# Two gated retention and convolution layers, then neighbourhood attention with context

A Trainium2 kernel in raw Bass, and a series of changes to it. Each change is traced through the code, then its result is given.

The kernel runs two layers that mix retention, a gated short convolution and a feed-forward, then one attention stage over neighbouring and context keys with a second feed-forward. Weights pass through four slots: ScalarE rounds each block to a high part, GpSimd forms the low part, and `product` sums three high/low matmuls into a PSUM bank. VectorE and ScalarE take the banks out, and VectorE uses `split` to make high and low tiles for the next matmuls. Counting semaphores such as `w_lo_ready`, `jobs_done`, `bank_free` and `tiles_ready` order the engines, and `fence()` drains VectorE between its own dependent instructions. Buffers sit at fixed SBUF offsets that later stages use again.

## The inputs

The reference program's inputs, by name, type and shape:

~~~text
x: float32 [1, 512, 1024]
positions: int32 [1, 512]
norm_mix: float32 [2, 1024]
w_in: float32 [2, 1024, 8192]
conv_w: float32 [2, 3, 1024]
w_conv_out: float32 [2, 1024, 1024]
ret_norm: float32 [2, 1024]
w_ret_out: float32 [2, 1024, 1024]
w_o: float32 [2, 1024, 1024]
norm_mlp: float32 [2, 1024]
w_up: float32 [2, 1024, 4096]
w_down: float32 [2, 4096, 1024]
norm_final: float32 [1024]
c_2: float32 [1, 1024]
ctx_2: float32 [1, 256, 1024]
c_ctx_2: float32 [1024]
l0_w_mod_2: float32 [1024, 6144]
l0_b_mod_2: float32 [6144]
l0_norm1_2: float32 [1024]
l0_norm2_2: float32 [1024]
l0_na_w_qkv_2: float32 [1024, 3072]
l0_na_q_gain_2: float32 [64]
l0_na_k_gain_2: float32 [64]
l0_na_rpb_2: float32 [16, 15, 31]
l0_na_w_o_2: float32 [1024, 1024]
l0_ffn_w_up_2: float32 [1024, 5632]
l0_ffn_conv_w_2: float32 [3, 2816]
l0_ffn_conv_b_2: float32 [2816]
l0_ffn_w_down_2: float32 [2816, 1024]
l1_w_mod_2: float32 [1024, 6144]
l1_b_mod_2: float32 [6144]
l1_norm1_2: float32 [1024]
l1_norm2_2: float32 [1024]
l1_hy_w_in_2: float32 [1024, 3072]
l1_hy_b_in_2: float32 [3072]
l1_hy_short_w_2: float32 [3, 3072]
l1_hy_short_b_2: float32 [3072]
l1_hy_f_w1_2: float32 [33, 64]
l1_hy_f_b1_2: float32 [64]
l1_hy_f_w2_2: float32 [64, 64]
l1_hy_f_b2_2: float32 [64]
l1_hy_f_w3_2: float32 [64, 64]
l1_hy_f_b3_2: float32 [64]
l1_hy_f_wout_2: float32 [64, 2048]
l1_hy_f_freq_2: float32 [64]
l1_hy_d_bias_2: float32 [1024]
l1_hy_w_out_2: float32 [1024, 1024]
l1_hy_b_out_2: float32 [1024]
l1_ffn_w_up_2: float32 [1024, 5632]
l1_ffn_conv_w_2: float32 [3, 2816]
l1_ffn_conv_b_2: float32 [2816]
l1_ffn_w_down_2: float32 [2816, 1024]
~~~

## The kernel

This version passes the check below. Parts that the changes do not touch are left out, as marked.

~~~python
from contextlib import ExitStack
import numpy as np
import concourse.bass as bass
from concourse import mybir
F32 = mybir.dt.float32
F32R = mybir.dt.float32r
I32 = mybir.dt.int32
ACT = mybir.ActivationFunctionType
ALU = mybir.AluOpType
AX_X = mybir.AxisListType.X
P = 128
D = 1024
DT = D // P
S = 512
DEPTH = 2
EPS = 1e-6
RING = 4
BLK = DT * P
RH, RQK, RV = 4, 128, 256
TOK = S // P
ROPE_BASE = 10000.0
FF = 4 * D
FF_GROUPS = FF // D
QK_JOBS = 2 * RH
V_JOBS = RH * RV // P
G_JOBS = RH * RV // P
PAIR_JOBS = 2 * DT
CONV_JOBS = 3 * DT
O_JOBS = DT
JOB_QK = 0
JOB_V = JOB_QK + QK_JOBS
JOB_G = JOB_V + V_JOBS
JOB_RET = JOB_G + G_JOBS
JOB_CONV = JOB_RET + PAIR_JOBS
JOB_MIX = JOB_CONV + CONV_JOBS
JOB_O = JOB_MIX + PAIR_JOBS
JOB_FF = JOB_O + O_JOBS
FF_GROUP_JOBS = 2 * DT
LAYER_JOBS = JOB_FF + FF_GROUPS * FF_GROUP_JOBS
TILE_H = 0
TILE_QK = TILE_H + DT
TILE_V = TILE_QK + QK_JOBS
TILE_OG = TILE_V + V_JOBS
TILE_BZ = TILE_OG + DT
TILE_MIX = TILE_BZ + DT
TILE_H2 = TILE_MIX + DT
TILE_FF = TILE_H2 + DT
LAYER_TILES = TILE_FF + FF_GROUPS * DT
EV_G = 0
EV_RET = EV_G + G_JOBS
EV_CONV = EV_RET + DT
EV_MIX = EV_CONV + DT
EV_FF = EV_MIX + DT
EV_LAYER = EV_FF + FF_GROUPS * DT
MOD_TILES = 6 * DT
MOD_LAYER = MOD_TILES // DEPTH
MOD_GROUP = MOD_LAYER // FF_GROUPS
MOD_CTX = 2 * DT * MOD_GROUP // MOD_TILES
MOD_REST = MOD_GROUP - MOD_CTX
MOD_GROUPS = MOD_TILES // MOD_GROUP
MOD_ORDER = [t for g in range(MOD_GROUPS) for t in
             [g * MOD_CTX + s for s in range(MOD_CTX)] + [2 * DT + g * MOD_REST + s for s in range(MOD_REST)]]
CTX = 256
GRID_W, GRID_H = 64, S // 64
NH, HD = 16, 64
WIN = 16
CT = CTX // P
QUARTERS = 4
QT_TILES = DT // QUARTERS
QT_HEADS = NH // QUARTERS
KEYS = 256
KEY0 = [0, 64, 192, 256]
KIND = [0, 1, 1, 2]
REAL = [slice(0, 192), slice(0, KEYS), slice(64, KEYS)]
REAL_KEYS = [s.stop - s.start for s in REAL]
MASKS = sum(REAL_KEYS)
MASK_OFF = [0, REAL_KEYS[0], REAL_KEYS[0] + REAL_KEYS[1]]
UNIT_KEYS = KEYS + CTX
BIAS_LEN = 3 * UNIT_KEYS
REACH_COLS = 32
REACH = REACH_COLS * GRID_H
TOEPLITZ_OFF = [REACH - 192, 0, 0]
V_STARTS = [0, 64, 192, 320, 384]
VA, VB, VC, VD, VE, VX0, VX1 = range(7)
V_COLS = QT_TILES * P
CHUNK_COLS = [[KEYS, KEYS + P, 64, 0], [KEYS, KEYS + P, 0, 128], [KEYS, KEYS + P, 128, 0], [KEYS, KEYS + P, 64, 128]]
SHARED_V = [VB, VD]
OWN_V = [[(VA, slice(0, 64)), (VC, slice(0, P))], [(VC, slice(0, P)), (VE, slice(64, P))]]
QT_JOBS = 3 * QT_TILES
QT_UNITS = QT_HEADS * TOK
ITEMS = 3 * QT_TILES
MASKED = 1e30
BIG = 3e38
# ... lines 94 to 96 left out
ATT_JOB = DEPTH * LAYER_JOBS
ATT_ROUND = ATT_JOB // RING
WO_ROUND = ATT_ROUND + QUARTERS * QT_JOBS // RING
FF2_ROUND = WO_ROUND + DT // RING
ATT_TILE = DEPTH * LAYER_TILES
ATT_EV = DEPTH * EV_LAYER
# ... lines 103 to 105 left out
PAR_RET = PAR_NORM2 + DT
PAR_CONV = PAR_RET + DT
PAR_LAYER = PAR_CONV + 3 * DT
PAR_FINAL = DEPTH * PAR_LAYER
PAR_N1 = PAR_FINAL + DT
PAR_N2 = PAR_N1 + DT
PAR_QG = PAR_N2 + DT
PAR_KG = PAR_QG + 1
PAR_CONV2 = PAR_KG + 1
PAR_CB2 = PAR_CONV2 + 3 * FF2_T
PAR_BMOD = PAR_CB2 + FF2_T
PAR_BCTX = PAR_BMOD + 2 * MOD_TILES
PAR_FREQ = PAR_BCTX + 4 * DT
PAR_COND = PAR_FREQ + 1
PARAMS = -(-(PAR_COND + 2 * DT) // 8) * 8
HALF_PI = float(np.pi / 2)
PI_LOW = 3.1415925
# ... lines 123 to 126 left out
ROUND_MAGIC = 12582912.0
def build(nc, x, ctx_in, weights, mod_weights, params, positions, decay, key_mask, rpb, block_ones, ident, out):
    ROUNDS = weights.shape[0] // RING
    LATE = 4
    ctx = ExitStack()
    with ctx:
        sem = lambda name: ctx.enter_context(nc.semaphore(name))
        KB = 1024
        base = -(-nc.sbuf_base // 64) * 64
        def at(name, offset, shape, dt=F32):
            return nc.alloc_sbuf_tensor_at(name, [P, *shape], dt, offset=base + offset)
        def pair(name, offset):
            return (at(name + "_hi", offset, [DT, S], F32R), at(name + "_lo", offset + 16 * KB, [DT, S], F32R),
                    at(name + "_hi_f", offset, [DT, S]), at(name + "_lo_f", offset + 16 * KB, [DT, S]))
        X = at("X", 0, [DT, S])
# ... lines 142 to 157 left out
        E = at("E", 104 * KB, [4, S])
        ROOT, SUMSQ = 2, 3
        ctx_acc = at("ctx_acc", 106 * KB, [MOD_CTX, P])
        mod_w = at("mod_w", 80 * KB, [MOD_GROUP, BLK])
        ST = at("ST", 112 * KB, [3, 2, S], F32R)
# ... lines 163 to 165 left out
        z_pos = at("z_pos", 124 * KB, [S], I32)
        z = at("z", 48 * KB, [2, S + 4])
        HC_hi = at("HC_hi", 80 * KB, [DT, CTX], F32R)
        HC_lo = at("HC_lo", 88 * KB, [DT, CTX], F32R)
        HC_lo_f = at("HC_lo_f", 88 * KB, [DT, CTX])
        ctx_sb = at("ctx_sb", 96 * KB, [DT, CTX])
        q_hi = at("q_hi", 96 * KB, [QT_TILES, S], F32R)
        q_lo = at("q_lo", 100 * KB, [QT_TILES, S], F32R)
        q_lo_f = at("q_lo_f", 100 * KB, [QT_TILES, S])
        k_hi = at("k_hi", 104 * KB, [QT_TILES * (S + CTX) + S - CTX], F32R)
        k_lo = at("k_lo", 110 * KB, [QT_TILES * (S + CTX) + S - CTX], F32R)
        k_lo_f = at("k_lo_f", 110 * KB, [QT_TILES * (S + CTX) + S - CTX])
        v_sb = at("v_sb", 116 * KB, [7, V_COLS])
        prob = at("prob", 123 * KB, [3, S])
        pt = at("pt", 129 * KB, [2, 4, 2, P])
        head_root = at("head_root", 129 * KB, [2, S])
        toeplitz = at("toeplitz", 138 * KB, [2, REACH])
        mask_sb = at("mask_sb", 140 * KB, [MASKS])
        block_sb = at("block_sb", 140 * KB + 4 * MASKS, [P])
        ident_sb = at("ident_sb", 141 * KB + 4 * MASKS, [P])
        bias = at("bias", 192 * KB, [2, BIAS_LEN])
        ctx_sq = at("ctx_sq", 116 * KB, [DT, CTX])
        ctx_sum = at("ctx_sum", 135 * KB, [CTX])
        ctx_root = at("ctx_root", 136 * KB, [CTX])
        gated = at("gated", 112 * KB, [2, S + 2])
        conv = at("conv", 120 * KB, [2, S])
        gains = at("gains", 204 * KB + 4 * PARAMS + 512 + 8 * MOD_TILES + 128, [3 * DT + 8])
        stat = at("stat", 204 * KB + 4 * PARAMS + 512 + 8 * MOD_TILES + 256, [12])
        MIN, SUM, INV, IDLE = 0, 3, 6, 9
        SCORE_BANKS, TURN_BANKS = (4, 5, 0), (6, 7, 1)
        ps = ctx.enter_context(nc.psum_tensor("ps", [P, 8, 512], F32))
        NORM_BANK, MOD_BANK, O_BANK = 4, 5, 6
        w_loaded = [sem(f"w_loaded{q}") for q in range(RING)]
        w_hi_ready = sem("w_hi_ready")
        w_lo_ready = sem("w_lo_ready")
        jobs_done = sem("jobs_done")
        bank_free = sem("bank_free")
        tiles_ready = sem("tiles_ready")
        v_banks = sem("v_banks")
        ev_ready = sem("ev_ready")
        ss_ready = sem("ss_ready")
        ms_ready = sem("ms_ready")
        rt_ready = sem("rt_ready")
        sc_ready = sem("sc_ready")
        st_ready = sem("st_ready")
        pv_done = sem("pv_done")
        o_copied = sem("o_copied")
        var_ready = sem("var_ready")
# ... lines 214 to 263 left out
        def _(pool):
            def low(n, q):
                pool.wait_ge(w_hi_ready, n + 1)
                nc.gpsimd.tensor_tensor(w_lo[:, q, :], w_raw[:, q, :], w_hi[:, q, :].bitcast(F32),
                                        ALU.subtract).then_inc(w_lo_ready, 1)
            def low_rounds(first, last):
                with pool.Fori(first, last) as i:
                    for q in range(RING):
                        low(i * RING + q, q)
            low_rounds(0, ATT_ROUND)
            pool.wait_ge(late_loaded, 16 * LATE)
            with pool.Fori(0, QUARTERS // 2) as b:
                for half in range(2):
                    for s in range(QT_JOBS):
                        low(b * (2 * QT_JOBS) + (ATT_JOB + half * QT_JOBS + s), (half * QT_JOBS + s) % RING)
                    for hh in range(QT_HEADS):
# ... lines 280 to 283 left out
                        for kind in range(3):
# ... lines 285 to 287 left out
                            last = nc.gpsimd.tensor_tensor(
                                bias[:, side, o:o + n], mask_sb[:, MASK_OFF[kind]:MASK_OFF[kind] + n],
                                toeplitz[:, side, t:t + n], ALU.subtract)
                        last.then_inc(bias_ready, 1)
            low_rounds(WO_ROUND, ROUNDS)
        @block.tensor
        def _(pe):
            def product(dst, w, xs, start, stop):
                for a, (l, r) in enumerate(((0, 0), (0, 1), (1, 0))):
                    mm = nc.tensor.matmul(dst, w[l], xs[r], start=start and a == 0, stop=stop and a == 2)
                return mm
            def job(n, q, hi, lo, tiles, kt=DT):
                pe.wait_ge(w_lo_ready, n + 1)
                pe.wait_ge(bank_free, n + 1)
                for k in range(kt):
                    if tiles is not None:
                        pe.wait_ge(tiles_ready, tiles + (k + 1))
                    mm = product(ps[:, q, :], (w_hi[:, q, k * P:(k + 1) * P], w_lo[:, q, k * P:(k + 1) * P]),
                                 (hi[:, k, :], lo[:, k, :]), k == 0, k == kt - 1)
                mm.then_inc(jobs_done, 1)
            def jobs(n0, count, hi, lo, tiles, kt=DT, before=None):
                with pe.Fori(0, count // RING) as i:
                    for q in range(RING):
                        if before is not None and q == 0:
                            pe.wait_ge(*before)
                        job(n0 + i * RING + q, q, hi, lo, tiles, kt)
            def norm_sum(v):
                pe.wait_ge(ss_ready, v + 1)
                nc.tensor.matmul(ps[:, NORM_BANK, :], ones[:, :], E[:, SUMSQ, :], start=True,
                                 stop=True).then_inc(ms_ready, 1)
            def value_jobs(n0, tiles):
                for i in range(V_JOBS // RING):
                    pe.wait_ge(w_lo_ready, n0 + (i + 1) * RING)
                    for t in range(TOK):
                        n = n0 + i * RING + t
                        pe.wait_ge(bank_free, n + 1)
                        for k in range(DT):
                            mm = product(
                                ps[:, t, :],
                                (H_hi[:, k, t * P:(t + 1) * P], H_lo[:, k, t * P:(t + 1) * P]),
                                [w[:, :, k * P:(k + 1) * P] for w in (w_hi, w_lo)], k == 0, k == DT - 1)
                        if t < TOK - 1:
                            mm.then_inc(v_banks, 1)
                    mm.then_inc(jobs_done, RING)
            def attention(L):
                pe.wait_ge(tiles_ready, L * LAYER_TILES + TILE_OG)
                def scores(u):
                    h, j = divmod(u, TOK)
                    if u >= 2:
                        pe.wait_ge(st_ready, L * 16 + (u - 1))
                    k_tile = slice(j * P, (j + 1) * P)
                    product(ps[:, 4 + u % 2, 0:S - j * P], (A_hi[:, RH + h, k_tile], A_lo[:, RH + h, k_tile]),
                            (A_hi[:, h, j * P:S], A_lo[:, h, j * P:S]), True, True).then_inc(sc_ready, 1)
                def values(u):
                    h, j = divmod(u, TOK)
                    pe.wait_ge(st_ready, L * 16 + (u + 1))
                    if j == 0 and h:
                        pe.wait_ge(o_copied, L * RH + h)
                    n = S - j * P
                    for t in range(2):
                        v = slice((2 * h + t) * P, (2 * h + t + 1) * P)
                        mm = product(ps[:, O_BANK + t, j * P:S], (V_hi[:, j, v], V_lo[:, j, v]),
                                     (ST[:, u % 3, 0, 0:n], ST[:, u % 3, 1, 0:n]), j == 0, j == TOK - 1)
                    mm.then_inc(pv_done, 1)
                def variance(h):
                    pe.wait_ge(o_copied, L * RH + (h + 1))
                    nc.tensor.matmul(ps[:, h, :], ones[:, :], Alf[:, h, :], start=True, stop=False)
                    nc.tensor.matmul(ps[:, h, :], ones[:, :], Alf[:, RH + h, :], start=False,
                                     stop=True).then_inc(var_ready, 1)
                units = RH * TOK
                scores(0)
                for u in range(units):
                    if u + 1 < units:
                        scores(u + 1)
                    values(u)
                    if u % TOK == 1 and u > TOK:
                        variance(u // TOK - 1)
                variance(RH - 1)
            pe.sem_inc(jobs_done, RING)
            pe.sem_inc(bank_free, RING)
            pe.sem_inc(mod_used, 1)
            pe.wait_ge(setup_done, 1)
            with pe.Fori(0, DEPTH) as L:
                n = L * LAYER_JOBS
                tiles = L * LAYER_TILES
                norm_sum(2 * L)
                jobs(n + JOB_QK, QK_JOBS, H_hi, H_lo, tiles + TILE_H)
                value_jobs(n + JOB_V, tiles + TILE_H)
                attention(L)
                jobs(n + JOB_G, G_JOBS, H_hi, H_lo, tiles + TILE_H, before=(dev_ready, L * RH + RH))
                with pe.Fori(0, PAIR_JOBS // RING) as i:
                    for q in range(RING):
                        if q % 2 == 0:
                            job(n + JOB_RET + i * RING + q, q, H_hi, H_lo, tiles + TILE_H)
                        else:
                            job(n + JOB_RET + i * RING + q, q, C_hi, C_lo, tiles + TILE_OG)
                jobs(n + JOB_CONV, CONV_JOBS, H_hi, H_lo, tiles + TILE_H)
# ... lines 385 to 392 left out
                with pe.Fori(0, FF_GROUPS // 2) as g2:
                    for half, (hi, lo) in enumerate(((A_hi, A_lo), (C_hi, C_lo))):
# ... lines 395 to 402 left out
                        for s in range(MOD_CTX):
                            mm = nc.tensor.matmul(ps[:, MOD_BANK, bass.ds((g * MOD_CTX + s + MOD_LAYER) * 2, 2)],
                                                  ctx_acc[:, s, :], ones[:, 0:2], start=True, stop=True)
                        mm.then_inc(mod_used, 1)
            norm_sum(2 * DEPTH)
            norm_sum(2 * DEPTH + 1)
# ... lines 409 to 411 left out
            def quarter(b, half):
                n0 = b * (2 * QT_JOBS) + (ATT_JOB + half * QT_JOBS)
                item0 = b * (2 * ITEMS) + half * ITEMS
                def slot(s):
                    return (half * QT_JOBS + s) % RING
                def head_sums(i):
                    width = CTX if i in (2, 4) else S
                    pe.wait_ge(sq_ready, item0 + (i + 1))
                    if i >= 2:
                        pe.wait_ge(hn_root, item0 + (i - 1))
                    nc.tensor.matmul(ps[:, 4 + i % 2, 0:width], block_sb[:, :], prob[:, i % 2, 0:width],
                                     start=True, stop=True).then_inc(hn_ready, 1)
                def ctx_keys(s, t):
                    q = slot(s)
                    pe.wait_ge(w_lo_ready, n0 + (s + 1))
                    for k in range(DT):
                        pe.wait_ge(hc_ready, k + 1)
                        mm = product(ps[:, 6 + t, 0:CTX],
                                     (w_hi[:, q, k * P:(k + 1) * P], w_lo[:, q, k * P:(k + 1) * P]),
                                     (HC_hi[:, k, :], HC_lo[:, k, :]), k == 0, k == DT - 1)
                    mm.then_inc(kc_mm, 1)
                def values():
                    pe.wait_ge(w_lo_ready, n0 + QT_JOBS)
                    pe.wait_ge(item_ready, item0 + 2)
                    q = slot(2 * QT_TILES)
                    for tile in range(7):
                        if tile == 4:
                            pe.wait_ge(hn_root, item0 + ITEMS)
                            pe.wait_ge(kc_read, (b * 2 + half) * QT_TILES + 2)
                        for k in range(DT):
                            if tile < len(V_STARTS):
# ... lines 443 to 449 left out
                        if tile % 2:
                            mm.then_inc(v_mm, 1)
                    mm.then_inc(jobs_done, 2)
                tiles = ATT_TILE
                job(n0, slot(0), H_hi, H_lo, tiles)
# ... lines 455 to 469 left out
                pe.wait_ge(item_ready, item0 + ITEMS)
                pe.wait_ge(v_ready, (b * 2 + half) * 4 + 4)
                def scores(u):
                    hh, i = divmod(u, TOK)
                    t, rows = hh // 2, slice(HD * (hh % 2), HD * (hh % 2) + HD)
                    qs = (q_hi[rows, t, i * P:(i + 1) * P], q_lo[rows, t, i * P:(i + 1) * P])
                    step = S - KEY0[i]
                    first = t * (S + CTX) + KEY0[i]
                    ks = [x[rows, first:first + 2 * step].rearrange("p (a n) -> p a n", n=step)[:, :, 0:KEYS]
                          for x in (k_hi, k_lo)]
                    product(ps[:, SCORE_BANKS[u % 3], :], qs, ks, True, True).then_inc(s_ready, 1)
                def turn(u):
                    pe.wait_ge(prob_ready, unit0 + (u + 1))
                    for c, at_col in enumerate(CHUNK_COLS[u % TOK]):
                        mm = nc.tensor.transpose(ps[:, TURN_BANKS[u % 3], c * P:(c + 1) * P],
                                                 prob[:, u % 3, at_col:at_col + P], ident_sb[:, :])
                    mm.then_inc(turned, 1)
                def weigh(pair_):
                    hh, side = divmod(pair_, TOK // 2)
# ... lines 489 to 500 left out
                    if side == TOK // 2 - 1:
                        mm.then_inc(o_ready, 1)
                scores(0)
                scores(1)
# ... lines 505 to 525 left out
        def _(act):
# ... lines 527 to 529 left out
            def ahead(r, q):
                s = (q + RING - 1) % RING
                m = r if q == 0 else r + 1
                if isinstance(m, int) and m >= ROUNDS:
                    return
                act.wait_ge(w_loaded[s], (m + 1) * 16)
                act.wait_ge(jobs_done, m * RING + (s + 1))
                nc.scalar.activation(w_hi[:, s, :], w_raw[:, s, :], ACT.Copy).then_inc(w_hi_ready, 1)
            def phase(r0, rounds, epilogue=None, per_body=1):
                with act.Fori(0, rounds // per_body) as i:
                    for s in range(per_body * RING):
                        r, q = r0 + i * per_body + s // RING, s % RING
                        ahead(r, q)
                        if epilogue is not None:
                            epilogue(r, i, s)
            def evacuate(r, q, func, dst):
                act.wait_ge(jobs_done, r * RING + (q + 1 + RING))
                nc.scalar.activation(dst, ps[:, q, :], func).then_inc(ev_ready, 1)
            def gates(dst):
                def epilogue(r, i, s):
                    if s % 2 == 0:
                        evacuate(r, s, ACT.Sigmoid, dst[:, s, :])
                return epilogue
            def root(v):
                act.wait_ge(ms_ready, v + 1)
                nc.scalar.activation(E[:, ROOT, :], ps[:, NORM_BANK, :], ACT.Sqrt, bias=eps[:, :],
                                     scale=1.0 / D).then_inc(rt_ready, 1)
            act.wait_ge(angles_ready, 1)
            nc.scalar.activation(rope[:, 0, :], Cf[:, 4, :], ACT.Sin).then_inc(sines_ready, 1)
            nc.scalar.activation(rope[:, 1, :], Cf[:, 5, :], ACT.Sin).then_inc(sines_ready, 1)
            nc.scalar.activation(cond[:, :, :], par[:, PAR_COND:PAR_COND + 2 * DT], ACT.Sigmoid).then_inc(cond_sig, 1)
            for q in range(RING - 1):
                act.wait_ge(w_loaded[q], 16)
                nc.scalar.activation(w_hi[:, q, :], w_raw[:, q, :], ACT.Copy).then_inc(w_hi_ready, 1)
            with act.Fori(0, DEPTH) as L:
                r = L * (LAYER_JOBS // RING)
                root(2 * L)
                phase(r + JOB_QK // RING, (QK_JOBS + V_JOBS) // RING)
                for h in range(RH):
                    act.wait_ge(pv_done, L * (RH * TOK) + TOK * (h + 1))
                    for t in range(2):
                        nc.scalar.activation(Clf[:, 2 * h + t, :], ps[:, O_BANK + t, :], ACT.Copy)
                        sq = nc.scalar.activation(Alf[:, h + RH * t, :], ps[:, O_BANK + t, :], ACT.Square)
                    sq.then_inc(o_copied, 1)
                    act.wait_ge(var_ready, L * RH + (h + 1))
                    nc.scalar.activation(Af[:, h, :], ps[:, h, :], ACT.Sqrt, bias=eps[:, :],
                                         scale=1.0 / RV).then_inc(dev_ready, 1)
                phase(r + JOB_G // RING, G_JOBS // RING,
                      lambda r, i, s: evacuate(r, s, ACT.Sigmoid, Bf[:, s, :]))
                phase(r + JOB_RET // RING, PAIR_JOBS // RING, gates(Bf))
                def conv_in(r, i, s):
                    if s % 3 == 0:
                        evacuate(r, s % RING, ACT.Copy, Cf[:, s % RING, :])
# ... lines 583 to 586 left out
                with act.Fori(0, FF_GROUPS) as g:
# ... lines 588 to 591 left out
                    phase(rg + DT // RING, DT // RING)
            act.wait_ge(jobs_done, ATT_JOB + RING)
            act.wait_ge(mod_used, DEPTH * FF_GROUPS + 1)
            act.dma_start(ctx_sb[:, :, :], ctx_in).then_inc(late_loaded, 16)
# ... lines 596 to 609 left out
                def place(s):
                    n = half * QT_JOBS + s
                    return r0 + n // RING, n % RING
# ... lines 613 to 625 left out
                def head_roots(i):
                    width = CTX if i in (2, 4) else S
                    act.wait_ge(hn_ready, item0 + (i + 1))
                    if i >= 2:
                        act.wait_ge(item_ready, item0 + (i - 1))
                    nc.scalar.activation(head_root[:, i % 2, 0:width], ps[:, 4 + i % 2, 0:width], ACT.Sqrt,
                                         bias=eps[:, :], scale=1.0 / HD).then_inc(hn_root, 1)
                def exponentials(u):
                    s = u % 3
                    act.wait_ge(min_ready, unit0 + (u + 1 + 2 * TOK))
                    nc.scalar.activation(prob[:, s, :], prob[:, s, :], ACT.Exp,
                                         bias=stat[:, MIN + s:MIN + s + 1], scale=-1.0,
                                         accum_out=stat[:, SUM + s:SUM + s + 1]).then_inc(exp_ready, 1)
                def copy_turned(u):
                    act.wait_ge(turned, unit0 + (u + 1))
                    nc.scalar.activation(pt[:, (u // 2) % 2, :, u % 2, :],
                                         ps[:, TURN_BANKS[u % 3], :].rearrange("p (c n) -> p c n", n=P),
                                         ACT.Copy).then_inc(pt_ready, 1)
# ... lines 644 to 699 left out
        def _(dve):
            fence = dve.drain
            V = nc.vector
            def split(whole, hi, lo, ready=tiles_ready):
                fence()
                V.tensor_copy(hi, whole)
                fence()
                V.tensor_tensor(lo, whole, hi.bitcast(F32), ALU.subtract).then_inc(ready, 1)
            def column(base, L, m=0):
                return par[:, bass.ds(L * PAR_LAYER + m + base, 1)]
            def job_done(r, q):
                dve.wait_ge(jobs_done, r * RING + (q + 1 + RING))
            def sum_squares(m, first):
                fence()
                V.tensor_tensor(E[:, 0, :], X[:, m, :], X[:, m, :], ALU.mult)
                fence()
                if first:
                    return V.tensor_copy(E[:, SUMSQ, :], E[:, 0, :])
                return V.tensor_tensor(E[:, SUMSQ, :], E[:, SUMSQ, :], E[:, 0, :], ALU.add)
            def norm(v, gain):
                dve.wait_ge(rt_ready, v + 1)
                V.reciprocal(E[:, ROOT, :], E[:, ROOT, :])
                fence()
                for m in range(DT):
                    V.scalar_tensor_tensor(out=Hlf[:, m, :], in0=X[:, m, :], scalar=gain(m),
                                           in1=E[:, ROOT, :], op0=ALU.mult, op1=ALU.mult)
                    split(Hlf[:, m, :], H_hi[:, m, :], H_lo[:, m, :])
            def add_to_stream(r, i, q, squares=False, first=False):
                job_done(r, q)
                m = i * RING + q
                add = V.tensor_tensor(X[:, m, :], X[:, m, :], ps[:, q, :], ALU.add)
                add.then_inc(bank_free, 1)
                if squares:
                    return sum_squares(m, first)
# ... lines 734 to 736 left out
            for m in range(DT):
                last = sum_squares(m, m == 0)
            last.then_inc(ss_ready, 1)
            dve.wait_ge(par_loaded, 48)
            V.tensor_copy(Cf[:, 0, :], z_pos[:, :])
# ... lines 742 to 765 left out
            dve.wait_ge(sines_ready, 2)
            V.tensor_scalar(rope[P // 2:P, 1, :], rope[P // 2:P, 1, :], -1.0, None, ALU.mult)
            dve.wait_ge(cond_sig, 1)
            V.tensor_tensor(cond[:, :, :].rearrange("p k c -> p (k c)"), cond[:, :, :].rearrange("p k c -> p (k c)"),
                            par[:, PAR_COND:PAR_COND + 2 * DT], ALU.mult)
            dve.drain().then_inc(setup_done, 1)
            with dve.Fori(0, DEPTH) as L:
                r = L * (LAYER_JOBS // RING)
                norm(2 * L, lambda m: column(PAR_NORM1 + m, L))
                with dve.Fori(0, QK_JOBS // RING) as i:
                    for q in range(RING):
                        job_done(r + JOB_QK // RING + i, q)
                        half = P // 2
                        V.tensor_tensor(Cf[:, 0, :], ps[:, q, :], rope[:, 0, :], ALU.mult)
                        V.tensor_tensor(Cf[half:P, 1, :], ps[0:half, q, :], rope[0:half, 1, :], ALU.mult)
                        V.tensor_tensor(Cf[0:half, 1, :], ps[half:P, q, :], rope[half:P, 1, :],
                                        ALU.mult).then_inc(bank_free, 1)
                        fence()
                        m = i * RING + q
                        V.tensor_tensor(Alf[:, m, :], Cf[:, 0, :], Cf[:, 1, :], ALU.add)
                        split(Alf[:, m, :], A_hi[:, m, :], A_lo[:, m, :])
                for i in range(V_JOBS // RING):
                    for t in range(TOK):
                        if t < TOK - 1:
                            dve.wait_ge(v_banks, (L * (V_JOBS // RING) + i) * (TOK - 1) + (t + 1))
                        else:
                            job_done(r + (JOB_V // RING + i), t)
                        bank = ps[:, t, :].rearrange("p (h v) -> p h v", v=RV)
                        V.tensor_reduce(small[:, 0:2], bank, AX_X, ALU.add)
                        fence()
                        V.tensor_scalar(small[:, 2:4], small[:, 0:2], -1.0 / RV, None, ALU.mult)
                        fence()
                        for h in range(2):
                            last = V.tensor_scalar(Cf[:, 0, h * RV:(h + 1) * RV], bank[:, h, :],
                                                   small[:, 2 + h:3 + h], None, ALU.add)
                        last.then_inc(bank_free, 1)
                        cols = slice(i * 512, (i + 1) * 512)
                        split(Cf[:, 0, :], V_hi[:, t, cols], V_lo[:, t, cols])
                for u in range(RH * TOK):
                    h, j = divmod(u, TOK)
                    n = S - j * P
                    dve.wait_ge(sc_ready, L * (RH * TOK) + (u + 1))
                    if u >= 3:
                        dve.wait_ge(pv_done, L * (RH * TOK) + (u - 2))
                    V.tensor_tensor(st_tmp[:, u % 2, 0:n], ps[:, 4 + u % 2, 0:n], decay_sb[:, h, 0:n], ALU.mult)
                    split(st_tmp[:, u % 2, 0:n], ST[:, u % 3, 0, 0:n], ST[:, u % 3, 1, 0:n], st_ready)
                for i in range(G_JOBS // RING):
                    for q in range(RING):
# ... lines 814 to 818 left out
                        dve.wait_ge(ev_ready, L * EV_LAYER + (EV_G + m + 1))
                        V.tensor_tensor(Bf[:, 4, :], Bf[:, q, :], ps[:, q, :], ALU.mult).then_inc(bank_free, 1)
                        V.scalar_tensor_tensor(out=Bf[:, 5, :], in0=Clf[:, m, :], scalar=column(PAR_RET + m, L),
                                               in1=Af[:, m // 2, :], op0=ALU.mult, op1=ALU.mult)
# ... lines 823 to 825 left out
                with dve.Fori(0, PAIR_JOBS // RING) as i:
                    for q in range(0, RING, 2):
                        dve.wait_ge(ev_ready, L * EV_LAYER + i * 2 + (EV_RET + q // 2 + 1))
                        job_done(r + JOB_RET // RING + i, q + 1)
                        V.tensor_tensor(Alf[:, i * 2 + q // 2, :], Bf[:, q, :], ps[:, q + 1, :],
                                        ALU.mult).then_inc(bank_free, 2)
                V.memset(z[:, :, 0:2], 0.0)
                with dve.Fori(0, DT // RING) as i:
                    for t in range(RING):
# ... lines 835 to 839 left out
                        V.tensor_tensor(z[:, t % 2, 2:S + 2], Cf[:, s % RING, :], ps[:, (s + 1) % RING, :],
                                        ALU.mult).then_inc(bank_free, 2)
                        fence()
                        V.tensor_scalar(Cf[:, 4, :], z[:, t % 2, 2:S + 2], column(PAR_CONV + 2 * DT, L, m), None, ALU.mult)
# ... lines 844 to 870 left out
                def ff_up(n_ev, hi, lo, lo_f):
                    with dve.Fori(0, DT // RING) as i:
                        for q in range(RING):
                            m = i * RING + q
                            dve.wait_ge(ev_ready, n_ev + i * RING + (q + 1))
                            V.tensor_tensor(lo_f[:, m, :], E[:, q, :], ps[:, q, :], ALU.mult).then_inc(bank_free, 1)
                            split(lo_f[:, m, :], hi[:, m, :], lo[:, m, :])
# ... lines 878 to 910 left out
            def by_column(ap):
                return ap.rearrange("p (r c) -> p c r", c=GRID_W)
            def in_columns(ap):
                return ap.rearrange("p (c r) -> p c r", r=GRID_H)
            by_group = mod[:, :].rearrange("p (g s w) -> p g s w", s=MOD_GROUP, w=2)
            def vector(which, m=0, who=0):
                if who:
                    return mod_ctx[:, (which * DT + m) * 2:(which * DT + m) * 2 + 1]
                at_tile = MOD_ORDER.index(which * DT + m)
                return mod[:, at_tile * 2:at_tile * 2 + 1]
            def all_of(which, who=0):
                if who:
                    return mod_ctx[:, 2 * which * DT:2 * (which + 1) * DT].rearrange(
                        "p (g s w) -> p g s w", s=MOD_CTX, w=2)[:, :, :, 0]
                if which < 2:
                    g = which * DT // MOD_CTX
                    return by_group[:, g:g + DT // MOD_CTX, 0:MOD_CTX, 0]
                g = (which - 2) * DT // MOD_REST
                return by_group[:, g:g + DT // MOD_REST, MOD_CTX:, 0]
# ... lines 930 to 940 left out
            for m in range(DT):
                V.scalar_tensor_tensor(out=X[:, m, :], in0=X[:, m, :], scalar=par[:, PAR_FINAL + m:PAR_FINAL + m + 1],
                                       in1=E[:, ROOT, :], op0=ALU.mult, op1=ALU.mult)
                last = sum_squares(m, m == 0)
            last.then_inc(ss_ready, 1)
            dve.wait_ge(late_loaded, 16 * LATE)
            V.tensor_tensor(ctx_sq[:, :, :].rearrange("p k t -> p (k t)"), ctx_sb[:, :, :].rearrange("p k t -> p (k t)"),
                            ctx_sb[:, :, :].rearrange("p k t -> p (k t)"), ALU.mult)
            fence()
            V.tensor_reduce(ctx_sum[:, :], ctx_sq[:, :, :].rearrange("p k t -> p t k"), AX_X,
                            ALU.add).then_inc(ctx_ss_ready, 1)
            V.memset(bias[:, :, :], 0.0)
            fence()
# ... lines 954 to 980 left out
            def quarter(b, half):
                r0 = b * (2 * QT_JOBS // RING) + ATT_ROUND
                item0 = b * (2 * ITEMS) + half * ITEMS
                unit0 = (b * 2 + half) * QT_UNITS
                q_gain, k_gain = gains[:, 3 * DT:3 * DT + 1], par[:, PAR_KG:PAR_KG + 1]
                def item(i):
                    s, is_ctx = ((0, False), (1, False), (2, True), (2, False), (3, True), (3, False))[i]
                    t = s % 2
                    width = CTX if is_ctx else S
                    first = t * (S + CTX) + (S if is_ctx else 0)
                    whole, hi, lo = ([a[:, t, :] for a in (q_lo_f, q_hi, q_lo)] if s < 2 else
                                     [a[:, first:first + width] for a in (k_lo_f, k_hi, k_lo)])
                    n = half * QT_JOBS + s
                    src = ps[:, 6 + t, 0:CTX] if is_ctx else ps[:, n % RING, :]
                    dve.wait_ge(hn_root, item0 + (i + 1))
                    V.reciprocal(head_root[:, i % 2, 0:width], head_root[:, i % 2, 0:width])
                    fence()
                    mul = V.scalar_tensor_tensor(out=whole, in0=src, scalar=q_gain if s < 2 else k_gain,
                                                 in1=head_root[:, i % 2, 0:width], op0=ALU.mult, op1=ALU.mult)
                    mul.then_inc(kc_read if is_ctx else bank_free, 1)
                    split(whole, hi, lo, item_ready)
                def least(u):
# ... lines 1003 to 1008 left out
                    V.tensor_tensor_reduce(prob[:, s, :], ps[:, SCORE_BANKS[s], :], bias[:, hh % 2, o:o + UNIT_KEYS],
                                           1.0, BIG, ALU.add, ALU.min, stat[:, MIN + s:MIN + s + 1]).then_inc(min_ready, 1)
                def divide(u):
                    s = u % 3
                    dve.wait_ge(exp_ready, unit0 + (u + 1))
                    V.reciprocal(stat[:, INV + s:INV + s + 1], stat[:, SUM + s:SUM + s + 1])
                    fence()
                    V.tensor_scalar(prob[:, s, :], prob[:, s, :], stat[:, INV + s:INV + s + 1], None,
                                    ALU.mult).then_inc(prob_ready, 1)
                def output(hh):
                    rows = slice(HD * (hh % 2), HD * (hh % 2) + HD)
                    m = (b * 2 + half) * QT_TILES + hh // 2
                    dve.wait_ge(o_ready, (b * 2 + half) * QT_HEADS + (hh + 1))
                    V.tensor_copy(A_hi[rows, m, :], ps[rows, 2 + hh % 2, :])
                    fence()
                    V.tensor_tensor(A_lo[rows, m, :], ps[rows, 2 + hh % 2, :], A_hi[rows, m, :].bitcast(F32),
                                    ALU.subtract).then_inc(o_split, 1)
                for i in range(ITEMS):
                    item(i)
                for pair_ in range(4):
# ... lines 1029 to 1032 left out
                    else:
                        dve.wait_ge(jobs_done, (b * 2 + half) * QT_JOBS + (ATT_JOB + QT_JOBS + RING))
                    V.tensor_copy(v_sb[:, first:first + count, :].rearrange("p a v -> p (a v)"),
                                  ps[:, 4 + pair_, 0:n]).then_inc(v_ready, 1)
                dve.drain().then_inc(bank_free, 2)
                least(0)
                least(1)
# ... lines 1040 to 1051 left out
            for i in range(DT // RING):
                for q in range(RING):
                    m = i * RING + q
                    job_done(WO_ROUND + i, q)
                    V.scalar_tensor_tensor(out=by_column(X[:, m, :]), in0=in_columns(ps[:, q, :]), scalar=vector(G1, m),
                                           in1=by_column(X[:, m, :]), op0=ALU.mult, op1=ALU.add).then_inc(bank_free, 1)
                    last = sum_squares(m, m == 0)
            last.then_inc(ss_ready, 1)
            V.memset(gated[:, :, 0:1], 0.0)
            V.memset(gated[:, :, S + 1:S + 2], 0.0)
            adaptive(2 * DEPTH + 2, 2 * DT, SH2, False)
            r, m0 = FF2_ROUND, 0
            for g, kt in enumerate(FF2_GROUPS):
                hi, lo, lo_f = ((A_hi, A_lo, Alf), (B_hi, B_lo, Blf))[g % 2]
                with dve.Fori(0, 2 * kt // RING) as i:
                    for t in range(2):
# ... lines 1068 to 1076 left out
                        V.scalar_tensor_tensor(out=conv[:, t, :], in0=gated[:, t, 2:S + 2], scalar=col(2),
                                               in1=conv[:, t, :], op0=ALU.mult, op1=ALU.add).then_inc(conv_ready, 1)
                        dve.wait_ge(ev_ready, m * 2 + (ATT_EV + 2))
                        job_done(r + i, 2 * t + 1)
                        k = i * 2 + t
                        V.tensor_tensor(lo_f[:, k, :], conv[:, t, :], ps[:, 2 * t + 1, :], ALU.mult).then_inc(bank_free, 2)
                        split(lo_f[:, k, :], hi[:, k, :], lo[:, k, :])
                r += 2 * kt // RING
                m0 += kt
                for i in range(DT // RING):
                    for q in range(RING):
                        m = i * RING + q
                        job_done(r + i, q)
                        add = V.scalar_tensor_tensor(out=X[:, m, :], in0=ps[:, q, :], scalar=vector(G2, m),
                                                     in1=X[:, m, :], op0=ALU.mult, op1=ALU.add)
                        add.then_inc(bank_free, 1)
                r += DT // RING
def tiles_of(w):
    k, m = w.shape
    return w.reshape(k // P, P, m // P, P).transpose(2, 1, 0, 3).reshape(m // P, P, k)
def columns(v):
    return np.ascontiguousarray(v.reshape(-1, P).T)
def hybrid_stream(w_in, w_conv_out, w_ret_out, w_o, w_up, w_down):
    t = tiles_of(w_in)
    conv_b, conv_c, conv_u = t[0:DT], t[DT:2 * DT], t[2 * DT:3 * DT]
    at = 3 * DT
    qk = t[at:at + QK_JOBS]
    v = t[at + QK_JOBS:at + QK_JOBS + V_JOBS]
    g = t[at + QK_JOBS + V_JOBS:at + QK_JOBS + V_JOBS + G_JOBS]
    gate_a, gate_b = t[-2 * DT:-DT], t[-DT:]
    both = lambda *parts: np.stack(parts, 1).reshape(-1, P, D)
    blocks = [qk, v, g, both(gate_b, tiles_of(w_ret_out)), both(conv_c, conv_u, conv_b),
              both(gate_a, tiles_of(w_conv_out)), tiles_of(w_o)]
    for i in range(FF_GROUPS):
        blocks += [tiles_of(w_up[:, i * D:(i + 1) * D]), tiles_of(w_down[i * D:(i + 1) * D])]
    return np.concatenate(blocks)
def decay_table():
    log_gamma = np.log1p(-np.exp2(-5.0 - np.arange(RH)))
    rel = np.arange(S)[None, :] - np.arange(P)[:, None]
    t = np.where(rel >= 0, np.exp(log_gamma[:, None, None] * np.maximum(rel, 0)), 0.0) * RQK ** -0.5
    return np.ascontiguousarray(t.transpose(1, 0, 2).astype(np.float32))
def stream_of_features(x):
    return np.ascontiguousarray(x.T.reshape(-1, P, x.shape[0]).transpose(1, 0, 2))
# ... lines 1120 to 1135 left out
def key_masks():
    masks = []
    for tile, kind in ((0, 0), (1, 1), (3, 2)):
        qc = tile * (P // GRID_H) + np.arange(P) // GRID_H
        kc = (KEY0[tile] + np.arange(KEYS)) // GRID_H
        first = np.clip(qc - WIN // 2, 0, GRID_W - WIN)[:, None]
        masks.append(np.where((kc >= first) & (kc < first + WIN), 0.0, MASKED)[:, REAL[kind]])
    return np.concatenate(masks, 1).astype(np.float32)
def toeplitz_biases(rpb):
    reach_left = WIN // 2
    cq, rq = np.arange(P) // GRID_H, np.arange(P) % GRID_H
    cl, rk = np.arange(REACH) // GRID_H - reach_left, np.arange(REACH) % GRID_H
    wide = np.pad(rpb, ((0, 2), (0, 0), (P // GRID_H, P // GRID_H + REACH_COLS)))
    dr = rk[None, :] - rq[:, None] + GRID_H - 1
    dc = cl[None, :] - cq[:, None] + WIN - 1 + P // GRID_H
    return np.ascontiguousarray(wide[:, dr, dc])
def parameters(a):
# ... lines 1153 to 1157 left out
    parts = layers + [
        columns(a["norm_final"]), columns(a["l0_norm1_2"]), columns(a["l0_norm2_2"]),
        np.tile(a["l0_na_q_gain_2"], 2)[:, None], np.tile(a["l0_na_k_gain_2"], 2)[:, None],
        columns(a["l0_ffn_conv_w_2"].reshape(-1)), columns(a["l0_ffn_conv_b_2"]),
        np.repeat(columns(a["l0_b_mod_2"])[:, MOD_ORDER], 2, axis=1),
        np.repeat(columns(a["l0_b_mod_2"])[:, :2 * DT], 2, axis=1), np.tile(freq, 2)[:, None], cond]
    p = np.concatenate(parts, 1)
    return np.pad(p, ((0, 0), (0, PARAMS - p.shape[1])))
def kernel(**inputs):
# ... lines 1167 to 1188 left out
    args = [nc.dram_tensor(name, v.shape, mybir.dt.from_np(v.dtype), kind="ExternalInput").ap()
            for name, v in arrays.items()]
    out = nc.dram_tensor("out", (P, DT, S), F32, kind="ExternalOutput").ap()
# ... lines 1192 to 1195 left out
~~~

## The check

Each version is built for the chip and then run in the instruction-level simulator with its race detector on. The run must end, and the outputs must be finite and agree with the reference within bounds. A version can fail by a data race (a PSUM bank conflict among them), a semaphore race, a deadlock, NaN or inf, wrong values, a read of memory that it has not written, or a refusal by the build. The simulator fills memory that was never written with NaN and refuses most reads of bytes that still belong to an earlier tile.

## Change 1, to the kernel above

This one passes the check and is taken as given; a later change starts from it.

~~~diff
--- before.py
+++ after.py
@@ -38,9 +38,9 @@
 FF_GROUP_JOBS = 2 * DT
 LAYER_JOBS = JOB_FF + FF_GROUPS * FF_GROUP_JOBS
 TILE_H = 0
-TILE_QK = TILE_H + DT
-TILE_V = TILE_QK + QK_JOBS
-TILE_OG = TILE_V + V_JOBS
+TILE_V = TILE_H + DT
+TILE_QK = TILE_V + V_JOBS
+TILE_OG = TILE_QK + QK_JOBS
 TILE_BZ = TILE_OG + DT
 TILE_MIX = TILE_BZ + DT
 TILE_H2 = TILE_MIX + DT
~~~

## Change 2, on top of change 1

~~~diff
--- before.py
+++ after.py
@@ -21,15 +21,17 @@
 ROPE_BASE = 10000.0
 FF = 4 * D
 FF_GROUPS = FF // D
+V_WIDE = 512
+V_TILES = D // V_WIDE
 QK_JOBS = 2 * RH
 V_JOBS = RH * RV // P
 G_JOBS = RH * RV // P
 PAIR_JOBS = 2 * DT
 CONV_JOBS = 3 * DT
 O_JOBS = DT
-JOB_QK = 0
-JOB_V = JOB_QK + QK_JOBS
-JOB_G = JOB_V + V_JOBS
+JOB_V = 0
+JOB_QK = JOB_V + V_JOBS
+JOB_G = JOB_QK + QK_JOBS
 JOB_RET = JOB_G + G_JOBS
 JOB_CONV = JOB_RET + PAIR_JOBS
 JOB_MIX = JOB_CONV + CONV_JOBS
@@ -316,19 +318,19 @@
                 nc.tensor.matmul(ps[:, NORM_BANK, :], ones[:, :], E[:, SUMSQ, :], start=True,
                                  stop=True).then_inc(ms_ready, 1)
             def value_jobs(n0, tiles):
+                pe.wait_ge(bank_free, n0 + RING)
                 for i in range(V_JOBS // RING):
-                    pe.wait_ge(w_lo_ready, n0 + (i + 1) * RING)
-                    for t in range(TOK):
-                        n = n0 + i * RING + t
-                        pe.wait_ge(bank_free, n + 1)
-                        for k in range(DT):
-                            mm = product(
-                                ps[:, t, :],
-                                (H_hi[:, k, t * P:(t + 1) * P], H_lo[:, k, t * P:(t + 1) * P]),
-                                [w[:, :, k * P:(k + 1) * P] for w in (w_hi, w_lo)], k == 0, k == DT - 1)
-                        if t < TOK - 1:
-                            mm.then_inc(v_banks, 1)
-                    mm.then_inc(jobs_done, RING)
+                    for q in range(RING):
+                        pe.wait_ge(w_lo_ready, n0 + i * RING + (q + 1))
+                        for kk in range(V_TILES):
+                            k = q * V_TILES + kk
+                            pe.wait_ge(tiles_ready, tiles + (k + 1))
+                            for t in range(TOK):
+                                mm = product(ps[:, i * TOK + t, :],
+                                             (H_hi[:, k, t * P:(t + 1) * P], H_lo[:, k, t * P:(t + 1) * P]),
+                                             [w[:, q, kk * V_WIDE:(kk + 1) * V_WIDE] for w in (w_hi, w_lo)],
+                                             k == 0, k == DT - 1)
+                        mm.then_inc(jobs_done, 1)
             def attention(L):
                 pe.wait_ge(tiles_ready, L * LAYER_TILES + TILE_OG)
                 def scores(u):
@@ -371,8 +373,8 @@
                 n = L * LAYER_JOBS
                 tiles = L * LAYER_TILES
                 norm_sum(2 * L)
+                value_jobs(n + JOB_V, tiles + TILE_H)
                 jobs(n + JOB_QK, QK_JOBS, H_hi, H_lo, tiles + TILE_H)
-                value_jobs(n + JOB_V, tiles + TILE_H)
                 attention(L)
                 jobs(n + JOB_G, G_JOBS, H_hi, H_lo, tiles + TILE_H, before=(dev_ready, L * RH + RH))
                 with pe.Fori(0, PAIR_JOBS // RING) as i:
@@ -564,7 +566,7 @@
             with act.Fori(0, DEPTH) as L:
                 r = L * (LAYER_JOBS // RING)
                 root(2 * L)
-                phase(r + JOB_QK // RING, (QK_JOBS + V_JOBS) // RING)
+                phase(r + JOB_V // RING, (V_JOBS + QK_JOBS) // RING)
                 for h in range(RH):
                     act.wait_ge(pv_done, L * (RH * TOK) + TOK * (h + 1))
                     for t in range(2):
@@ -772,6 +774,22 @@
             with dve.Fori(0, DEPTH) as L:
                 r = L * (LAYER_JOBS // RING)
                 norm(2 * L, lambda m: column(PAR_NORM1 + m, L))
+                for i in range(V_JOBS // RING):
+                    job_done(r + (JOB_V // RING + i), RING - 1)
+                    for t in range(TOK):
+                        bank = ps[:, i * TOK + t, :].rearrange("p (h v) -> p h v", v=RV)
+                        V.tensor_reduce(small[:, 0:2], bank, AX_X, ALU.add)
+                        fence()
+                        V.tensor_scalar(small[:, 2:4], small[:, 0:2], -1.0 / RV, None, ALU.mult)
+                        fence()
+                        for h in range(2):
+                            last = V.tensor_scalar(Cf[:, 0, h * RV:(h + 1) * RV], bank[:, h, :],
+                                                   small[:, 2 + h:3 + h], None, ALU.add)
+                        if i == 0:
+                            last.then_inc(bank_free, 2)
+                        cols = slice(i * 512, (i + 1) * 512)
+                        split(Cf[:, 0, :], V_hi[:, t, cols], V_lo[:, t, cols])
+                fence()
                 with dve.Fori(0, QK_JOBS // RING) as i:
                     for q in range(RING):
                         job_done(r + JOB_QK // RING + i, q)
@@ -784,23 +802,6 @@
                         m = i * RING + q
                         V.tensor_tensor(Alf[:, m, :], Cf[:, 0, :], Cf[:, 1, :], ALU.add)
                         split(Alf[:, m, :], A_hi[:, m, :], A_lo[:, m, :])
-                for i in range(V_JOBS // RING):
-                    for t in range(TOK):
-                        if t < TOK - 1:
-                            dve.wait_ge(v_banks, (L * (V_JOBS // RING) + i) * (TOK - 1) + (t + 1))
-                        else:
-                            job_done(r + (JOB_V // RING + i), t)
-                        bank = ps[:, t, :].rearrange("p (h v) -> p h v", v=RV)
-                        V.tensor_reduce(small[:, 0:2], bank, AX_X, ALU.add)
-                        fence()
-                        V.tensor_scalar(small[:, 2:4], small[:, 0:2], -1.0 / RV, None, ALU.mult)
-                        fence()
-                        for h in range(2):
-                            last = V.tensor_scalar(Cf[:, 0, h * RV:(h + 1) * RV], bank[:, h, :],
-                                                   small[:, 2 + h:3 + h], None, ALU.add)
-                        last.then_inc(bank_free, 1)
-                        cols = slice(i * 512, (i + 1) * 512)
-                        split(Cf[:, 0, :], V_hi[:, t, cols], V_lo[:, t, cols])
                 for u in range(RH * TOK):
                     h, j = divmod(u, TOK)
                     n = S - j * P
@@ -1101,11 +1102,12 @@
     conv_b, conv_c, conv_u = t[0:DT], t[DT:2 * DT], t[2 * DT:3 * DT]
     at = 3 * DT
     qk = t[at:at + QK_JOBS]
-    v = t[at + QK_JOBS:at + QK_JOBS + V_JOBS]
+    v = w_in[:, (at + QK_JOBS) * P:(at + QK_JOBS + V_JOBS) * P]
+    v = v.reshape(-1, V_TILES, P, V_JOBS * P // V_WIDE, V_WIDE).transpose(3, 0, 2, 1, 4).reshape(-1, P, D)
     g = t[at + QK_JOBS + V_JOBS:at + QK_JOBS + V_JOBS + G_JOBS]
     gate_a, gate_b = t[-2 * DT:-DT], t[-DT:]
     both = lambda *parts: np.stack(parts, 1).reshape(-1, P, D)
-    blocks = [qk, v, g, both(gate_b, tiles_of(w_ret_out)), both(conv_c, conv_u, conv_b),
+    blocks = [v, qk, g, both(gate_b, tiles_of(w_ret_out)), both(conv_c, conv_u, conv_b),
               both(gate_a, tiles_of(w_conv_out)), tiles_of(w_o)]
     for i in range(FF_GROUPS):
         blocks += [tiles_of(w_up[:, i * D:(i + 1) * D]), tiles_of(w_down[i * D:(i + 1) * D])]
~~~

The change runs the V jobs before the QK jobs, contraction slice by slice into all eight PSUM banks, with the V weights repacked to match. Two things are to be checked: whether banks 4 to 7 pass between `norm_sum`, the modulation sums, `value_jobs` and `attention` only after their last reads, and whether `bank_free` and `jobs_done` still count so that each wait covers its bank and weight slot.

`root(2 * L)` reads bank 4 and raises `rt_ready`; `norm` waits for that before writing H, and the group in banks 4 to 7 (`i` = 1) starts after all eight H tiles. Bank 5's modulation sums have only ScalarE or VectorE as readers (the Trainium skill's PSUM page). The starting version passes, its `attention` overwrites bank 5 each layer, and neither engine's code from `root` or `norm` up to that point reads these sums, so those reads precede the layer's `root` and `norm`. Banks 6 and 7 were copied before `dev_ready`, which the previous layer's G jobs awaited. `attention` needs `TILE_OG` = 24 = 8 H, 8 V and 8 QK splits, whose fences follow the V reads. Banks 4 to 7 pass safely.

`value_jobs` starts at `bank_free` n0 + 4, when every earlier job has freed. Group 0 frees in twos: n0 + 6, 8, 10, 12. QK jobs on banks 0 to 3 wait for n0 + 9, 10, 11, 12, each after its bank's read. `jobs_done` rises once per slot; `job_done(..., RING - 1)` covers all four.

`fence()` after the V loop orders the last read of `Cf[:, 0, :]` before QK overwrites it.

Verdict: it passes the check.

Result: the version passed the check.

## Change 3, to the kernel above

~~~diff
--- before.py
+++ after.py
@@ -21,6 +21,8 @@
 ROPE_BASE = 10000.0
 FF = 4 * D
 FF_GROUPS = FF // D
+V_WIDE = 512
+V_TILES = D // V_WIDE
 QK_JOBS = 2 * RH
 V_JOBS = RH * RV // P
 G_JOBS = RH * RV // P
@@ -1101,11 +1103,12 @@
     conv_b, conv_c, conv_u = t[0:DT], t[DT:2 * DT], t[2 * DT:3 * DT]
     at = 3 * DT
     qk = t[at:at + QK_JOBS]
-    v = t[at + QK_JOBS:at + QK_JOBS + V_JOBS]
+    v = w_in[:, (at + QK_JOBS) * P:(at + QK_JOBS + V_JOBS) * P]
+    v = v.reshape(-1, V_TILES, P, V_JOBS * P // V_WIDE, V_WIDE).transpose(3, 0, 2, 1, 4).reshape(-1, P, D)
     g = t[at + QK_JOBS + V_JOBS:at + QK_JOBS + V_JOBS + G_JOBS]
     gate_a, gate_b = t[-2 * DT:-DT], t[-DT:]
     both = lambda *parts: np.stack(parts, 1).reshape(-1, P, D)
-    blocks = [qk, v, g, both(gate_b, tiles_of(w_ret_out)), both(conv_c, conv_u, conv_b),
+    blocks = [v, qk, g, both(gate_b, tiles_of(w_ret_out)), both(conv_c, conv_u, conv_b),
               both(gate_a, tiles_of(w_conv_out)), tiles_of(w_o)]
     for i in range(FF_GROUPS):
         blocks += [tiles_of(w_up[:, i * D:(i + 1) * D]), tiles_of(w_down[i * D:(i + 1) * D])]
~~~

The change repacks the V weights on the host into 512-column slices and puts them ahead of the QK weights in `blocks`, leaving the device code as it was. Two things are to be checked: whether the order of `blocks` matches the job numbers `JOB_QK` and `JOB_V`, and whether each packed V block holds the rows and columns that `value_jobs` reads from `w_hi` and `w_lo`.

`weights` is consumed in job order, `RING` blocks per round. `JOB_QK = 0` takes blocks 0 to 7 and `JOB_V = JOB_QK + QK_JOBS` takes blocks 8 to 15. The new `blocks` puts the eight V blocks at 0 to 7 and the eight QK blocks at 8 to 15. Both groups count eight, so `JOB_G` = 16 still fits and no semaphore sees a difference. But the QK jobs multiply H by V weights, and the vector engine rotates the result with `rope` into A as queries and keys. `value_jobs` multiplies H by QK weights and stores that as V.

Packed block 4i + q holds row tiles 2q and 2q + 1, each 512 columns wide. `value_jobs` reads `w[:, :, k * P:(k + 1) * P]` as row tile k, so for block 0 and k = 1 that slice would be row tile 0, columns 128 to 255. This is a second fault. The swapped order is met first, at job 0, where `job` cuts the packed V block the same way. Every read is in bounds, so the run ends with wrong values.

Verdict: it gives wrong values.

Result: the version gave wrong values.

~~~text
output 0 (1, 512, 1024): relative error 1.397e+00 (under 2e-2 is asked for); farthest at (0, 190, 434): -296.8103942871094 for 301.9423522949219
~~~

## Change 4, to the kernel above

~~~diff
--- before.py
+++ after.py
@@ -172,9 +172,11 @@
         q_hi = at("q_hi", 96 * KB, [QT_TILES, S], F32R)
         q_lo = at("q_lo", 100 * KB, [QT_TILES, S], F32R)
         q_lo_f = at("q_lo_f", 100 * KB, [QT_TILES, S])
-        k_hi = at("k_hi", 104 * KB, [QT_TILES * (S + CTX) + S - CTX], F32R)
-        k_lo = at("k_lo", 110 * KB, [QT_TILES * (S + CTX) + S - CTX], F32R)
-        k_lo_f = at("k_lo_f", 110 * KB, [QT_TILES * (S + CTX) + S - CTX])
+        k_hi = at("k_hi", 104 * KB, [QT_TILES, S + CTX], F32R)
+        k_lo = at("k_lo", 110 * KB, [QT_TILES, S + CTX], F32R)
+        k_lo_f = at("k_lo_f", 110 * KB, [QT_TILES, S + CTX])
+        k_runs_hi = at("k_runs_hi", 104 * KB, [QT_TILES * (S + CTX) + S - CTX], F32R)
+        k_runs_lo = at("k_runs_lo", 110 * KB, [QT_TILES * (S + CTX) + S - CTX], F32R)
         v_sb = at("v_sb", 116 * KB, [7, V_COLS])
         prob = at("prob", 123 * KB, [3, S])
         pt = at("pt", 129 * KB, [2, 4, 2, P])
@@ -476,7 +478,7 @@
                     step = S - KEY0[i]
                     first = t * (S + CTX) + KEY0[i]
                     ks = [x[rows, first:first + 2 * step].rearrange("p (a n) -> p a n", n=step)[:, :, 0:KEYS]
-                          for x in (k_hi, k_lo)]
+                          for x in (k_runs_hi, k_runs_lo)]
                     product(ps[:, SCORE_BANKS[u % 3], :], qs, ks, True, True).then_inc(s_ready, 1)
                 def turn(u):
                     pe.wait_ge(prob_ready, unit0 + (u + 1))
@@ -987,9 +989,8 @@
                     s, is_ctx = ((0, False), (1, False), (2, True), (2, False), (3, True), (3, False))[i]
                     t = s % 2
                     width = CTX if is_ctx else S
-                    first = t * (S + CTX) + (S if is_ctx else 0)
-                    whole, hi, lo = ([a[:, t, :] for a in (q_lo_f, q_hi, q_lo)] if s < 2 else
-                                     [a[:, first:first + width] for a in (k_lo_f, k_hi, k_lo)])
+                    cols = slice(S, S + CTX) if is_ctx else slice(0, S)
+                    whole, hi, lo = (a[:, t, cols] for a in ((q_lo_f, q_hi, q_lo) if s < 2 else (k_lo_f, k_hi, k_lo)))
                     n = half * QT_JOBS + s
                     src = ps[:, 6 + t, 0:CTX] if is_ctx else ps[:, n % RING, :]
                     dve.wait_ge(hn_root, item0 + (i + 1))
~~~

The change declares `k_hi`, `k_lo` and `k_lo_f` as two-dimensional buffers and adds flat aliases `k_runs_hi` and `k_runs_lo` for the reads in `scores`. Two things are to be checked: whether `a[:, t, cols]` in `item` names the intended columns for both q and k, and whether the runs in `scores` stay inside the aliases and read only bytes that `item` wrote and ordered before them.

For q, `s < 2` is never a context item, so `cols` is `slice(0, S)`, the whole 512 columns of `q_lo_f`, `q_hi` and `q_lo`. For k, row `t` of a `[QT_TILES, S + CTX]` buffer starts at element 768t. `slice(0, S)` and `slice(S, S + CTX)` therefore name 768t to 768t + 511 and 768t + 512 to 768t + 767. The columns are the intended ones.

In `scores`, unit 0 has `first` = 0 and `step` = 512, so its runs are elements 0 to 255 and 512 to 767. The largest slice ends at 768 + 1024 = 1792, the alias's length, and the last element read is 1535. The wait for `item_ready, item0 + ITEMS` puts all six splits first.

The four k items write through `k_hi`, `k_lo_f` and `k_lo`. `k_runs_hi` is a separate 7 KB allocation over the 6 KB `k_hi` at 104 KB. The first matmul of `product` reads `k_runs_hi` while its bytes still belong to `k_hi`, and the simulator refuses that. On a chip the bytes and their order would be right; only the simulator's ownership rule is broken.

Verdict: it reads memory that it has not written, or goes out of bounds.

Result: the version read memory that it had not written, or went out of bounds.

~~~text
RuntimeError: Attempt to read data for sbuf tensor k_runs_hi_97 (id: 54) accessed memory that's potentially conflicting with
  - k_hi_94 (line 137, 
~~~
